# A change to a kernel

A Trainium2 kernel in raw Bass. Each change is traced through the code before it is run; then its result is given, and at the end why.

## The inputs

From the reference program:

~~~python
D_MODEL = 1024
BATCH = 1
SEQ = 512
DEPTH = 2
DEC_BATCH = 8
DEC_SEQ = 1
PAST_LEN = 256
PAGE_SIZE = 128
D_PLE = 256
N_AB_LAYERS = (DEPTH + 1) // 2
N_C_LAYERS = DEPTH // 2
H_A = 8
HD_A = 64
D_A = H_A * HD_A
D_B = D_MODEL - D_A
CONV_B = 3
D_RNN = D_MODEL
N_BLK_C = 8
BS_C = D_RNN // N_BLK_C
CONV_C = 4
LRU_C = 8.0
D_FF = 2816
Q_BLOCK = 128
N_NORMS = 7
EPS = 1e-6
NEG = -1e30
D_IN_AB = 3 * D_A + H_A + 3 * D_B
AB_SPLITS = (D_A, 2 * D_A, 3 * D_A, 3 * D_A + H_A, 3 * D_A + H_A + D_B, 3 * D_A + H_A + 2 * D_B)
kernel_name = 'fox_conv_rglru_hybrid_step'
~~~

The reference program's inputs, by name, type and shape:

~~~text
x_prompt: float32 [1, 512, 1024]
x_sample: float32 [8, 1, 1024]
p_prompt: float32 [2, 1, 512, 256]
p_sample: float32 [2, 8, 1, 256]
cache_k: float32 [20, 1, 128, 8, 64]
cache_v: float32 [20, 1, 128, 8, 64]
cache_logf: float32 [20, 1, 128, 8]
state_conv_b: float32 [8, 1, 2, 512]
state_conv_c: float32 [8, 1, 3, 1024]
state_h_c: float32 [8, 1, 1024]
page_table: int32 [8, 2]
norms: float32 [2, 7, 1024]
ffn1_wi: float32 [2, 1024, 5632]
ffn1_wo: float32 [2, 2816, 1024]
ffn2_wi: float32 [2, 1024, 5632]
ffn2_wo: float32 [2, 2816, 1024]
ple_w_pe: float32 [2, 256, 1024]
ple_w_pg: float32 [2, 1024, 1024]
ab_w_in: float32 [1, 1024, 3080]
ab_b_f: float32 [1, 8]
ab_conv_w: float32 [1, 3, 512]
ab_w_out: float32 [1, 1024, 1024]
c_w_in: float32 [1, 1024, 2048]
c_conv_w: float32 [1, 4, 1024]
c_conv_b: float32 [1, 1024]
c_w_rg: float32 [1, 8, 128, 128]
c_b_rg: float32 [1, 1024]
c_w_ig: float32 [1, 8, 128, 128]
c_b_ig: float32 [1, 1024]
c_lam: float32 [1, 1024]
c_w_out: float32 [1, 1024, 1024]
~~~

## The kernel

This version passes the check below. Parts that the changes do not touch are left out, as marked.

~~~python
import math
from contextlib import ExitStack
import numpy as np
import concourse.bass as bass
from concourse import mybir
F32 = mybir.dt.float32
F32R = mybir.dt.float32r
I32 = mybir.dt.int32
ALU = mybir.AluOpType
ACT = mybir.ActivationFunctionType
AXX = mybir.AxisListType.X
P = 128
D = 1024
KC = D // P
SEQ, DEC = 512, 8
TOK = SEQ + DEC
HALF = TOK // 2
# ... lines 18 to 24 stand in the diff
CB, CC = 3, 4
# ... lines 26 to 28 left out
PAST = PAGES * PAGE
BH = DEC * HEADS
NN = 7
EPS = 1e-6
NEG = -1e30
# ... lines 34 to 40 stand in the diff
_at = 0
for _name, _n in (("norm", DEPTH * NN * KC), ("bf", 1), ("convb_w", CB * AC), ("convc_w", CC * KC),
# ... lines 43 to 54 left out
C_TILES = [("xr", 4), ("gates", 0), ("xr", 5), ("gates", 1), ("xr", 6), ("gates", 2), ("xr", 7), ("gates", 3),
           ("gt", 2), ("gates", 4), ("gt", 3), ("gates", 5), ("gt", 4), ("gates", 6), ("gt", 5), ("gates", 7),
# ... lines 57 to 74 stand in the diff
            js = [self.job[name] for name in names]
            for j, a in zip(js, [self.acc[j] for j in js[1:] + js[:1]]):
                self.acc[j] = a
        self.turn = [self.acc[:j].count(a) for j, a in enumerate(self.acc)]
# ... lines 79 to 85 stand in the diff
    pl = Plan()
    def first_group(s, units):
# ... lines 88 to 94 left out
        pl.add_job(f"{s}.first1.1", units[1])
        pl.add_job(f"{s}.first2.1", units[2])
# ... lines 97 to 104 stand in the diff
        pl.add_job(f"{s}.out0")
        pl.add_job(f"{s}.out1", f"{s}.out0")
        for pair in LAST_PAIRS:
            pl.add_job(f"{s}.{pair}.0")
        pl.add_job(f"{s + 1}.post0")
        for pair in LAST_PAIRS:
# ... lines 111 to 131 stand in the diff
            pl.add_unit(f"{s}.pe{m}", ("ple_w_pe", layer, 0, PLE_K, [col(m, 4)]))
# ... lines 133 to 139 left out
        pl.add_job(f"{s}.gate6")
        pl.add_job(f"{s}.gate7", f"{s}.gate6")
        embed(4)
        if s + 1 < SUBS:
            pl.early[len(pl.units)] = f"{s}.gate6"
    def ab(s):
        w = ("ab_w_in", 0, 0, KC)
        f0 = 3 * D_A
        gate0, c0, x0 = (f0 + HEADS + n * D_A for n in range(3))
# ... lines 149 to 204 left out
        for unit, job in (("xr6", "xr4"), ("gt2", "xr6"), ("gt4", "gt2"), ("gt6", "gt4"), ("out2", "gt6"),
                          ("out4", "gt7")):
            pl.early[pl.unit[f"{s}.{unit}"]] = f"{s}.{job}"
    for layer in range(DEPTH):
# ... lines 209 to 213 left out
PLAN = make_plan()
S_AB, S_C = 1, 5
# ... lines 216 to 220 left out
HALVED = PLAN.unit[f"{S_C}.out6"]
def trunk(nc, weights, params_d, const_d, x_d, p_d, kpages_d, vpages_d, lfpages_d, table_d,
# ... lines 223 to 230 stand in the diff
        def sb(name, shape, dt=F32):
            return ctx.enter_context(nc.sbuf_tensor(name, shape, dt))
        def sem(name):
            return ctx.enter_context(nc.semaphore(name))
        def overlay(*groups):
            made, most = [], 0
            for group in groups:
                with ExitStack() as own:
                    made += [own.enter_context(nc.sbuf_tensor(n, s, dt)) for n, s, dt in group]
                    most = max(most, sum(4 * math.prod(s[1:]) for _, s, _ in group))
            sb("under_" + groups[0][0][0], [P, (most + 63) // 4])
            return made
# ... lines 243 to 251 stand in the diff
        mean_of = sb("mean_of", [P, P])
        one = sb("one", [P, 1])
        eps = sb("eps", [P, 1])
        table_use = sb("table_use", [P, 1])
        rs_pre = sb("rs_pre", [P, TOK])
        rs_post = sb("rs_post", [P, TOK])
        xsum = sb("xsum", [P, TOK])
        ysum = sb("ysum", [P, TOK])
# ... lines 260 to 266 stand in the diff
        y, ring, v_tok, xi = overlay(
# ... lines 268 to 280 stand in the diff
             ("conv", [P, AC, TOK], F32), ("sc", [P, QB, SEQ], F32), ("pt", [P, QB, SEQ], F32),
# ... lines 282 to 299 left out
        def par(name, i=0, n=1, parts=P):
            at = PARAMS[name][0] + i
            return params[0:parts, at:at + n]
# ... lines 303 to 306 left out
        def pre_gain(s, c):
            return gain(s, (0, 2, 4, 6)[s % 4], c)
# ... lines 309 to 314 left out
        def cols(ap, half):
            return ap[:, half * HALF:(half + 1) * HALF]
        def two(ap):
            return ap.rearrange("p (a n) -> p a n", a=2)
        def half_of(ap, half):
            return ap[:, :, half * HALF:(half + 1) * HALF]
# ... lines 321 to 324 left out
        def acc_of(name):
            return acc[PLAN.acc[J[name]]]
# ... lines 327 to 336 left out
        def tile_of(j):
# ... lines 338 to 348 stand in the diff
        hi_ready, lo_ready = sem("hi_ready"), sem("lo_ready")
        acc_ready = sem("acc_ready")
        drained = [sem(f"drained{i}") for i in range(ACCS)]
        consts_made = sem("consts_made")
        half_made, nl_act, nl_made = sem("half_made"), sem("nl_act"), sem("nl_made")
# ... lines 354 to 359 left out
        silu_ready, h_ready = sem("silu_ready"), sem("h_ready")
        hidh_ready, hidl_ready = sem("hidh_ready"), sem("hidl_ready")
# ... lines 362 to 378 left out
        swapped_loaded = [sem(f"swapped_loaded{c}") for c in range(AC)]
# ... lines 380 to 386 stand in the diff
            j = J[name_or_j] if isinstance(name_or_j, str) else name_or_j
            eng.wait_ge(acc_ready, j + 1)
        def wait_drained(eng, name):
            eng.wait_ge(drained[PLAN.acc[J[name]]], PLAN.turn[J[name]] + 1)
        def drains(ins, name):
            ins.then_inc(drained[PLAN.acc[J[name]]], 1)
# ... lines 393 to 406 left out
        def wait_first(eng, s, i):
            for half in range(2):
                wait_drained(eng, f"{s}.first{i // 2}.{half}")
        @block.sync
        def _(sp):
# ... lines 412 to 418 stand in the diff
                    if i == 0 and n == 0:
                        sp.dma_start(params[:, gains], params_d[:, gains]).then_inc(in_gains, 16)
                    c = 2 * i + n
# ... lines 422 to 432 stand in the diff
            sp.wait_ge(y_stored, 16 * KC)
        @block.gpsimd
        def _(pool):
# ... lines 436 to 545 left out
        def _(act):
            order = [0]
            def chained(ins):
                order[0] += 1
                ins.then_inc(act_order, 1)
# ... lines 551 to 565 stand in the diff
                nc.scalar.activation(w_hi[n][:, part], raw(n)[:, part], ACT.Copy)\
                    .then_inc(quarter_hi if i < 3 else hi_ready, 1)
# ... lines 568 to 653 left out
            def hidden(s, j):
                g, up = gu_of(s, j)[:, 0, :], gu_of(s, j)[:, 1, :]
                if s == 0 and j == 0:
                    done(f"{s}.u0")
                if s % 4 and j < 3:
                    wait_first(act, s, 2 * j)
                else:
                    wait_drained(act, f"{s}.g{j}")
# ... lines 662 to 669 stand in the diff
                    wait_job(act, f"{POSTS[POSTS.index(s + 1) - 1]}.post1")
                nc.scalar.activation(ysq[1] if m else ysum[:, :], y[:, m, :], ACT.Square).then_inc(ysq_ready, 1)
            def square_pair(s, pair):
                n = LAST_PAIRS.index(pair[:5]) + 3 * int(pair[-1])
                wait_drained(act, f"{s}.{pair}")
# ... lines 675 to 681 left out
            def out_squares(s):
# ... lines 683 to 689 left out
                done(f"{s}.out23.0")
# ... lines 691 to 702 stand in the diff
                chained(nc.scalar.activation(xsq[0][0:HEADS, :], t[0][0:HEADS, :], ACT.Abs))
                nc.scalar.activation(xsq[1][0:HEADS, :], xsq[0][0:HEADS, :], ACT.Exp, scale=-1.0).then_inc(f_exp, 1)
                act.wait_ge(in_params, 16)
# ... lines 706 to 884 left out
        def _(dve):
            order = [0]
            def chained(ins):
                order[0] += 1
                ins.then_inc(dve_order, 1)
                dve.wait_ge(dve_order, order[0])
# ... lines 891 to 906 stand in the diff
# ... lines 907 to 1115 left out
            def scaled(out, name):
                wait_job(dve, name)
                drains(nc.vector.tensor_tensor(two(out), tile_of(J[name]), two(rs_pre[:, :]), ALU.mult), name)
            def hidden(s, j):
# ... lines 1120 to 1126 stand in the diff
                else:
                    if s == 0 and j == 0:
                        done(f"{s}.u0")
                    scaled(g, f"{s}.g{j}")
# ... lines 1131 to 1136 stand in the diff
                dve.wait_ge(h_ready, tile)
# ... lines 1138 to 1143 stand in the diff
                out = half_of(y[:, at:at + 2, :], half)
                wait_job(dve, name)
                drains(nc.vector.tensor_tensor(out, tile_of(J[name]), out, ALU.add) if IS_FFN(s) else
# ... lines 1147 to 1171 left out
            def old_taps():
                state = par("state_c", 0, KC * (CC - 1) * DEC).rearrange("p (c j b) -> p c j b", c=KC, j=CC - 1)
                w = lambda j: par("convc_w", j * KC, KC).unsqueeze(2).broadcast_to([P, KC, DEC])
                product = t[0][:, 0:KC * DEC].rearrange("p (c b) -> p c b", c=KC)
                chained(nc.vector.tensor_tensor(state[:, :, 0, :], state[:, :, 0, :], w(0), ALU.mult))
                for j in range(1, CC - 1):
# ... lines 1178 to 1199 stand in the diff
                    name = f"{s}.dec_s{i}"
# ... lines 1201 to 1203 left out
                    if i == STEPS - 1:
                        chained(ins)
                        ins = nc.vector.tensor_tensor(dtmp[:, :], acc_of(name)[0:BH, 1, 0:DEC], same_b, ALU.mult)
# ... lines 1207 to 1253 left out
                def softmax(h):
                    for qb in range(QB):
# ... lines 1256 to 1263 left out
                        ins = nc.vector.scalar_tensor_tensor(
# ... lines 1265 to 1509 left out
        def _(pe):
            def claim(j):
                if PLAN.turn[j]:
                    pe.wait_ge(drained[PLAN.acc[j]], PLAN.turn[j])
                return acc[PLAN.acc[j]]
            def chunk(a, slot, at, hi, lo, first, last, width=P):
                for n, (w, m) in enumerate(((w_hi, hi), (w_hi, lo), (w_lo, hi))):
                    for half in range(2):
                        ins = nc.tensor.matmul(a[0:width, half, 0:HALF], w[slot][:, at:at + width],
                                               m[:, half * HALF:(half + 1) * HALF],
                                               start=first and n == 0, stop=last and n == 2)
                return ins
# ... lines 1522 to 1524 left out
            def tile(name, n, ks, at, inp, wait=None, width=P, after=None):
                j = J[name]
                a = claim(j)
# ... lines 1528 to 1534 stand in the diff
            def wait_unit(n):
                pe.wait_ge(lo_ready, n + 1)
            def pair(s, names, unit, ks=KC, tiles=2, inp=None):
                n = U[f"{s}.{unit}"]
                wait_unit(n)
                for i, name in enumerate(names):
                    tile(f"{s}.{name}", n, ks, lambda c: (c * tiles + i) * P, inp or act_in)
            def k_outer(jobs, units, inp, wait_hi, wait_lo, chunks=range(KC), before_last=lambda: None):
                accs = [claim(j) for j in jobs]
                def product(n, c, w, part, start, stop):
# ... lines 1545 to 1551 stand in the diff
                    unit = units[n // 2]
# ... lines 1553 to 1587 left out
            def half_pair(name, unit, half, inp, wait_hi=None, wait_lo=None, before=None):
# ... lines 1589 to 1593 left out
                for c in range(KC):
# ... lines 1595 to 1599 left out
                    hi, lo = cols(hi, half), cols(lo, half)
                    for k, (w, part, wait) in enumerate(((w_hi, hi, wait_hi), (w_lo, hi, None), (w_hi, lo, wait_lo))):
                        if wait is not None:
# ... lines 1603 to 1609 stand in the diff
                n = U[f"{s}.out2"]
# ... lines 1611 to 1629 left out
            def begin_whole(s):
# ... lines 1631 to 1643 left out
                if s:
# ... lines 1645 to 1669 stand in the diff
                accs = [claim(J[f"{s}.out0"]), claim(J[f"{s}.out1"])]
                wait_unit(n)
                def halves(i, w, part, start, stop):
# ... lines 1673 to 1686 stand in the diff
                for kind, i in order:
                    hi, lo = inp(chunks[i])
# ... lines 1689 to 1858 left out
            def recurrent(s):
                begin(s, "xr0")
                for kind, c in C_TILES:
                    n = U[f"{s}.{'ri' if kind == 'gates' else kind}{c // 2 * 2}"]
                    wait_unit(n)
                    if kind == "gates":
# ... lines 1865 to 1871 stand in the diff
# ... lines 1872 to 1890 left out
def kernel(**inputs):
# ... lines 1892 to 1902 left out
    stream = np.empty(PLAN.size, f32)
    for _, at, size, (array, layer, k0, ks, ranges) in PLAN.units:
# ... lines 1905 to 1907 left out
    blocks = {
        "norm": by_chunk(a["norms"]),
        "bf": np.concatenate([a["ab_b_f"][0], np.zeros(P - HEADS, f32)]),
        "convb_w": by_chunk(a["ab_conv_w"][0]), "convc_w": by_chunk(a["c_conv_w"][0]),
        "convc_b": by_chunk(a["c_conv_b"][0]), "b_rg": by_chunk(a["c_b_rg"][0]),
        "b_ig": by_chunk(a["c_b_ig"][0]), "lam": by_chunk(a["c_lam"][0]),
# ... lines 1914 to 1938 left out
    for name, value in host.items():
        value = np.ascontiguousarray(value)
        arrays[f"in_{name}"] = value
        args.append(nc.dram_tensor(f"in_{name}", value.shape, mybir.dt.from_np(value.dtype), kind="ExternalInput").ap())
# ... lines 1943 to 1962 left out
~~~

## The check

Each version is built for the chip and then run in the instruction-level simulator with its race detector on. The run must end, and the outputs must be finite and agree with the reference within bounds. A version can fail by a data race, a semaphore race, a deadlock, NaN or inf, wrong values, a read of memory that it has not written, or a refusal by the build. The simulator fills memory that was never written with NaN and refuses most reads of bytes that still belong to an earlier tile. The race detector takes semaphore waits and drains, with what follows from them, as order. Queue order serves between TensorE's matmuls and transposes, except in the row-tile case below; on another engine it does not order a compute instruction's write after an earlier compute instruction's read, whatever the distance. It also counts as data races, when nothing orders them, two engines on one PSUM bank and 32-partition quadrant, reads included; two matmuls from different row tiles of one tiling mode into one bank and quadrant; and two Pool instructions in which different Q7 cores both read or both write the same 16 partitions, the cores being counted from each operand's start partition. A wait on an engine's compute instruction covers its earlier compute instructions. Most reads of SBUF or PSUM bytes last written under another tensor's name are refused, padding included.

## Change 1, to the kernel above

~~~diff
--- before.py
+++ after.py
@@ -18,7 +18,8 @@
 DEPTH = 2
 D_FF = 2816
 FT = D_FF // P
-HID = (14, FT - 14)
+PHASES = ((0, 7), (7, 14), (14, FT))
+ROWS = max(b - a for a, b in PHASES)
 HEADS, HD = 8, 64
 AC = HEADS * HD // P
 D_A = HEADS * HD
@@ -34,7 +35,11 @@
 QB = SEQ // P
 ACCS = 4
 UNIT = 2048
-SLOTS = 3
+ARENA = 3 * UNIT
+QUAD = 2 * P
+SUMS = 7 * QUAD
+LOADS = 5
+FORMS = 6
 RING = 4
 STEPS = DEC * PAGES // RING
 PARAMS = {}
@@ -57,18 +62,32 @@
            ("gt", 6), ("gt", 7)]
 LAST_PAIRS = ("out23", "out45", "out67")
 SUBS = 4 * DEPTH
+FIRST_SUM = lambda s: 6 if s % 4 else 5
 class Plan:
     def __init__(self):
         self.job, self.units, self.unit, self.last_of, self.early, self.size = {}, [], {}, {}, {}, 0
+        self.loads, self.top, self.last_of_sums = [], 0, {}
     def add_job(self, name, unit=None):
         self.job[name] = len(self.job)
         if unit is not None:
             self.last_of[unit] = name
     def add_unit(self, name, what):
-        size = what[3] * sum(b - a for a, b in what[4])
-        self.unit[name] = len(self.units)
-        self.units.append((name, self.size, size, what))
-        self.size += P * size
+        self.place(name, [what], UNIT)
+    def place(self, name, pieces, span):
+        start = -(-self.top // UNIT) * UNIT if span == UNIT else self.top
+        if start + span > ARENA:
+            start = 0
+        self.top = start + span
+        sizes = [what[3] * sum(b - a for a, b in what[4]) for what in pieces]
+        self.unit[name] = len(self.loads)
+        self.loads.append((name, self.size, sum(sizes), start, span, len(pieces)))
+        for what, size in zip(pieces, sizes):
+            self.units.append((name, self.size, size, what))
+            self.size += P * size
+    def blockers(self, n):
+        at, span = self.loads[n][3:5]
+        return [m for m in range(max(0, n - 8), n)
+                if self.loads[m][3] < at + span and at < self.loads[m][3] + self.loads[m][4]]
     def share_accs(self, turned):
         self.acc = [j % ACCS for j in range(len(self.job))]
         for names in turned:
@@ -79,7 +98,7 @@
     def refills(self):
         split_at = {self.unit[u] + 2: job for u, job in self.last_of.items()}
         split_at.update(self.early)
-        return {split_at[n]: n for n in range(2, len(self.units))}
+        return {split_at[n]: n for n in range(2, len(self.loads)) if n in split_at}
 def col(i, n=1):
     return (i * P, (i + n) * P)
 def make_plan():
@@ -97,8 +116,9 @@
         pl.early[pl.unit[units[2]]] = f"{s}.first0.0"
     def out_tiles(s, what, ks):
         for m in range(KC):
-            pl.add_unit(f"{s}.part{m}", (*what, 0, ks, [col(m)]))
-            pl.add_job(f"{s}.part{m}", f"{s}.part{m}")
+            if m % 2 == 0:
+                pl.add_unit(f"{s}.part{ks[0]}.{m}", (*what, ks[0], ks[1] - ks[0], [col(m, 2)]))
+            pl.add_job(f"{s}.part{ks[0]}.{m}", f"{s}.part{ks[0]}.{m - 1}" if m % 2 else None)
     def out_pairs(s, what, k0=0):
         for m in range(0, KC, 2):
             pl.add_unit(f"{s}.out{m}", (*what, k0, KC, [col(m, 2)]))
@@ -111,21 +131,33 @@
             pl.add_job(f"{s}.{pair}.1", f"{s}.out{pair[3]}")
         pl.early[pl.unit[f"{s}.out6"]] = f"{s}.out23.0"
     def ffn(s, name, layer):
-        for half, k0 in enumerate((0, HID[0])):
-            for j in range(k0, k0 + HID[half]):
-                pl.add_unit(f"{s}.in{j}", (name + "_wi", layer, 0, KC, [col(j), col(FT + j)]))
-            j0 = k0
-            if half == 0 and s % 4:
+        w = (name + "_wi", layer)
+        for a, b in PHASES:
+            for j in range(a, b):
+                if j < FIRST_SUM(s):
+                    pl.add_unit(f"{s}.in{j}", (*w, 0, KC, [col(j), col(FT + j)]))
+                else:
+                    pl.place(f"{s}.sums{j}", [(*w, 6, 2, [col(j)]), (*w, 4, 2, [col(j)]),
+                                              (*w, 6, 2, [col(FT + j)]), (*w, 4, 2, [col(FT + j)])], SUMS)
+                    pl.place(f"{s}.plain{j}", [(*w, 0, 4, [col(j), col(FT + j)])], UNIT // 2)
+            j0 = a
+            if a == 0 and s % 4:
                 first_group(s, [f"{s}.in0", f"{s}.in1", f"{s}.in2"])
                 j0 = 3
-            for j in range(j0, k0 + HID[half]):
+            for j in range(j0, b):
+                if j >= FIRST_SUM(s):
+                    for part in "abc":
+                        pl.add_job(f"{s}.{part}{j}")
+                    pl.add_job(f"{s}.d{j}")
+                    pl.last_of_sums[f"{s}.plain{j}"] = f"{s}.d{j}"
+                    continue
                 if j == 0:
                     pl.add_job(f"{s}.pre")
                 pl.add_job(f"{s}.g{j}")
                 pl.add_job(f"{s}.u{j}", f"{s}.in{j}")
-            if half == 0:
-                out_tiles(s, (name + "_wo", layer), HID[0])
-        out_pairs(s, (name + "_wo", layer), HID[0])
+            if b < FT:
+                out_tiles(s, (name + "_wo", layer), (a, b))
+        out_pairs(s, (name + "_wo", layer), PHASES[-1][0])
     def ple(s, layer):
         gate = lambda m: pl.add_unit(f"{s}.gate{m}", ("ple_w_pg", layer, 0, KC, [col(m, 2)]))
         def embed(m):
@@ -223,8 +255,11 @@
           y_o, k_o, v_o, logf_o, cx_o, cbstate_o, xr_o, ccstate_o, h_o):
     J, U = PLAN.job, PLAN.unit
     REFILL = PLAN.refills()
-    n_units = len(PLAN.units)
-    last_job = [J[PLAN.last_of[name]] for name, *_ in PLAN.units]
+    n_units = len(PLAN.loads)
+    is_sums = lambda n: PLAN.loads[n][4] == SUMS
+    sums_count = lambda n: sum(is_sums(m) for m in range(n + 1))
+    last_job = [None if is_sums(n) else J[{**PLAN.last_of, **PLAN.last_of_sums}[PLAN.loads[n][0]]]
+                for n in range(n_units)]
     ch_rows = nc.dram_tensor("ch_rows", (HEADS, SEQ), F32, kind="Internal").ap()
     ctx = ExitStack()
     with ctx:
@@ -243,9 +278,10 @@
         x = sb("x", [P, KC, TOK])
         act_hi = sb("act_hi", [P, KC, TOK], F32R)
         act_lo = sb("act_lo", [P, KC, TOK], F32R)
-        w_hi = [sb(f"w_hi{i}", [P, UNIT], F32R) for i in range(SLOTS)]
-        w_raw, w_lo = zip(*(overlay([(f"raw{i}", [P, UNIT], F32)], [(f"w_lo{i}", [P, UNIT], F32R)])
-                            for i in range(SLOTS)))
+        hi_arena = sb("w_hi", [P, ARENA], F32R)
+        raw_arena, lo_arena = overlay([("raw", [P, ARENA], F32)], [("w_lo", [P, ARENA], F32R)])
+        w_hi, w_raw, w_lo = ([m[:, at:at + span] for _, _, _, at, span, _ in PLAN.loads]
+                             for m in (hi_arena, raw_arena, lo_arena))
         params = sb("params", [P, N_PARAMS])
         half_norm = sb("half_norm", [P, DEPTH * NN * KC])
         const = sb("const", [P, N_CONST])
@@ -260,7 +296,8 @@
         xsq = [sb(f"xsq{i}", [P, TOK]) for i in range(2)]
         ysq_both = sb("ysq", [P, 2, TOK])
         ysq = [ysq_both[:, i, :] for i in range(2)]
-        t = [sb(f"t{i}", [P, TOK]) for i in range(2)]
+        t_both = sb("t", [P, 2 * TOK])
+        t = [t_both[:, i * TOK:(i + 1) * TOK] for i in range(2)]
         lru = sb("lru", [P, 4 * KC])
         xr_tail = sb("xr_tail", [P, KC, CC - 1 + DEC])
         h_tail = sb("h_tail", [P, KC, 1 + DEC])
@@ -268,13 +305,15 @@
             [("y", [P, KC, TOK], F32)],
             [("ring", [P, RING, D_A], F32), ("v_tok", [P, QB, D_A], F32)],
             [("xi", [P, KC, TOK], F32)])
-        (hid_hi, hid_lo, gu0, gu1,
+        (hid_hi, hid_lo, gu0, gu1, form_hi, form_lo, _, form_raw,
          p_raw, p_hi, p_lo, sig,
          q, k, v, conv, sc, pt, ckb, logf, ch, cq, nmx, den, rden, cx_tail,
          qbd, kqbd, sT, dlf, dch, ds, dsn, pT, onew, dnmx, dden, dtmp,
          lru_a, lru_v, gt, xc_hi, xc_lo) = overlay(
-            [("hid_hi", [P, HID[0], TOK], F32R), ("hid_lo", [P, HID[0], TOK], F32R),
-             ("gu0", [P, 2, TOK], F32), ("gu1", [P, 2, TOK], F32)],
+            [("hid_hi", [P, ROWS, TOK], F32R), ("hid_lo", [P, ROWS, TOK], F32R),
+             ("gu0", [P, 2, TOK], F32), ("gu1", [P, 2, TOK], F32),
+             ("form_hi", [P, FORMS, TOK], F32R), ("form_lo", [P, FORMS, TOK], F32R)],
+            [("under_form_lo", [P, 2 * ROWS + 4 + FORMS, TOK], F32), ("form_raw", [P, FORMS, TOK], F32)],
             [("p_raw", [P, PLE_K, TOK], F32), ("p_hi", [P, PLE_K, TOK], F32R), ("p_lo", [P, PLE_K, TOK], F32R),
              ("sig", [P, KC, TOK], F32)],
             [("q", [P, AC, TOK], F32), ("k", [P, AC, TOK], F32), ("v", [P, AC, TOK], F32),
@@ -338,11 +377,13 @@
             return acc[PLAN.acc[j]][:, :, 0:HALF]
         in_x = [sem(f"in_x{c}") for c in range(KC)]
         in_gains, in_params, in_const, in_table = (sem(n) for n in ("in_gains", "in_params", "in_const", "in_table"))
-        raw_loaded = [sem(f"raw_loaded{i}") for i in range(SLOTS)]
+        raw_loaded = [sem(f"raw_loaded{i}") for i in range(LOADS)]
         quarter_loaded = [[sem(f"quarter_loaded{n}_{i}") for i in range(3)] + [raw_loaded[n]] for n in range(2)]
         quarter_hi, quarter_lo = sem("quarter_hi"), sem("quarter_lo")
         half_hi, half_lo = sem("half_hi"), sem("half_lo")
         p_loaded = sem("p_loaded")
+        sums_made, sums_used = sem("sums_made"), sem("sums_used")
+        form_made, formh_ready, forml_ready = sem("form_made"), sem("formh_ready"), sem("forml_ready")
         ring_loaded = sem("ring_loaded")
         spare_loaded = sem("spare_loaded")
         lf_loaded = sem("lf_loaded")
@@ -380,7 +421,23 @@
         dve_order, act_order = sem("dve_order"), sem("act_order")
         block = ctx.enter_context(nc.Block())
         def raw(n, size=UNIT):
-            return w_raw[n % SLOTS][:, 0:size]
+            return w_raw[n][:, 0:size]
+        def wait_raw(eng, n):
+            eng.wait_ge(raw_loaded[n % LOADS], 16 * (n // LOADS + 1))
+        def split_size(n):
+            return SUMS if is_sums(n) else PLAN.loads[n][2]
+        def quad(n, i, count=1):
+            return w_raw[n][:, i * QUAD:(i + count) * QUAD]
+        def blocks(c, half):
+            return half_of(y[:, c:c + 2, :], half)
+        def form_of(i):
+            if i < FORMS:
+                return form_hi[:, i, :], form_lo[:, i, :]
+            return act_hi[:, 4, :], act_lo[:, 4, :]
+        def row_of(j):
+            return j - max(a for a, b in PHASES if a <= j)
+        def form_count(s, n):
+            return 11 * (s // 2) + n
         def gu_of(s, j):
             return gu[j] if s % 4 and j < 3 else gu[(j - 3) % 2 if s % 4 else j % 2]
         def wait_job(eng, name_or_j):
@@ -412,7 +469,7 @@
             gains = slice(*(PARAMS["norm"][0] + i for i in (0, DEPTH * NN * KC)))
             for i in range(4):
                 for n in range(2):
-                    at, size = PLAN.units[n][1:3]
+                    at, size = PLAN.loads[n][1:3]
                     part = slice(i * size // 4, (i + 1) * size // 4)
                     sp.dma_start(raw(n)[:, part], weights[at:at + P * size].rearrange("(p n) -> p n", p=P)[:, part])\
                         .then_inc(quarter_loaded[n][i], 16)
@@ -422,11 +479,17 @@
                     sp.dma_start(x[:, c, :], x_d[:, c, :]).then_inc(in_x[c], 16)
             sp.dma_start(params[:, gains.stop:], params_d[:, gains.stop:]).then_inc(in_params, 16)
             for n in range(2, n_units):
-                at, size = PLAN.units[n][1:3]
-                if n >= SLOTS:
-                    sp.wait_ge(acc_ready, last_job[n - SLOTS] + 1)
-                sp.dma_start(raw(n, size), weights[at:at + P * size].rearrange("(p n) -> p n", p=P))\
-                    .then_inc(raw_loaded[n % SLOTS], 16)
+                at, size, pieces = PLAN.loads[n][1], PLAN.loads[n][2], PLAN.loads[n][5]
+                before = PLAN.blockers(n)
+                jobs = [last_job[m] for m in before if not is_sums(m)]
+                if jobs:
+                    sp.wait_ge(acc_ready, max(jobs) + 1)
+                sums = [m for m in before if is_sums(m)]
+                if sums:
+                    sp.wait_ge(sums_used, sums_count(max(sums)))
+                sp.dma_start(raw(n, size).rearrange("p (q n) -> p q n", q=pieces),
+                             weights[at:at + P * size].rearrange("(q p n) -> p q n", q=pieces, p=P))\
+                    .then_inc(raw_loaded[n % LOADS], 16)
             for m in range(KC):
                 sp.wait_ge(ple_x, KC * (DEPTH - 1) + m + 1)
                 sp.dma_start(y_o[:, m, :], x[:, m, :]).then_inc(y_stored, 16)
@@ -551,15 +614,17 @@
                 act.wait_ge(act_order, order[0])
             def done(name):
                 if name in REFILL:
-                    n = REFILL[name]
-                    size = PLAN.units[n][2]
-                    act.wait_ge(raw_loaded[n % SLOTS], 16 * (n // SLOTS + 1))
-                    at = 0
-                    if n == HALVED:
-                        at = size // 2
-                        nc.scalar.activation(w_hi[n % SLOTS][:, 0:at], raw(n, at), ACT.Copy).then_inc(half_hi, 1)
-                    nc.scalar.activation(w_hi[n % SLOTS][:, at:size], raw(n, size)[:, at:size], ACT.Copy)\
-                        .then_inc(hi_ready, 1)
+                    split(REFILL[name])
+            def split(n):
+                size = split_size(n)
+                wait_raw(act, n)
+                if is_sums(n):
+                    act.wait_ge(sums_made, sums_count(n))
+                at = 0
+                if n == HALVED:
+                    at = size // 2
+                    nc.scalar.activation(w_hi[n][:, 0:at], raw(n, at), ACT.Copy).then_inc(half_hi, 1)
+                nc.scalar.activation(w_hi[n][:, at:size], raw(n, size)[:, at:size], ACT.Copy).then_inc(hi_ready, 1)
             def split_quarter(n, i):
                 part = slice(i * UNIT // 4, (i + 1) * UNIT // 4)
                 act.wait_ge(quarter_loaded[n][i], 16)
@@ -662,8 +727,34 @@
                 nc.scalar.activation(g, g, ACT.Silu).then_inc(silu_ready, 1)
                 if s or j:
                     done(f"{s}.u{j}")
+                if j == FIRST_SUM(s) - 1:
+                    last_forms(s)
                 act.wait_ge(h_ready, FT * (s // 2) + j + 1)
-                nc.scalar.activation(hid_hi[:, j if j < HID[0] else j - HID[0], :], up, ACT.Copy).then_inc(hidh_ready, 1)
+                nc.scalar.activation(hid_hi[:, row_of(j), :], up, ACT.Copy).then_inc(hidh_ready, 1)
+            def forms(s):
+                for n, (made, i, raw_form) in enumerate((
+                        (1, 3, blocks(4, 0)), (2, 0, two(form_raw[:, 0, :])), (3, 1, two(form_raw[:, 1, :])),
+                        (4, 2, two(form_raw[:, 2, :])), (1, 4, blocks(6, 0)), (1, 5, blocks(6, 1)))):
+                    act.wait_ge(form_made, 5 * (s // 2) + made)
+                    nc.scalar.activation(two(form_hi[:, i, :]), raw_form, ACT.Copy).then_inc(formh_ready, 1)
+            def last_forms(s):
+                wait_job(act, f"{s}.u{FIRST_SUM(s) - 1}")
+                act.wait_ge(form_made, 5 * (s // 2) + 5)
+                nc.scalar.activation(act_hi[:, 4, :], y[:, 4, :], ACT.Copy).then_inc(formh_ready, 1)
+                for c in range(4):
+                    nc.scalar.activation(act_hi[:, c, :], y[:, c, :], ACT.Copy).then_inc(formh_ready, 1)
+            def sum_hid_hi(s, j):
+                act.wait_ge(h_ready, FT * (s // 2) + j + 1)
+                nc.scalar.activation(hid_hi[:, row_of(j), :], gu_of(s, j)[:, 1, :], ACT.Copy).then_inc(hidh_ready, 1)
+            def sum_hidden(s, j, previous):
+                if previous:
+                    sum_hid_hi(s, j - 1)
+                n = U[f"{s}.sums{j}"] + 2
+                split(n)
+                split(n + 1)
+                g = gu_of(s, j)[:, 0, :]
+                wait_drained(act, f"{s}.c{j}")
+                nc.scalar.activation(g, g, ACT.Silu).then_inc(silu_ready, 1)
             def squares(s, m):
                 wait_drained(act, f"{s}.out{m}")
                 if POSTS.index(s + 1):
@@ -691,12 +782,18 @@
                 square_pair(s, "out45.0")
                 square_pair(s, "out67.0")
             def ffn(s):
-                for j in range(HID[0]):
-                    hidden(s, j)
-                for m in range(KC):
-                    done(f"{s}.part{m}")
-                for j in range(HID[0], FT):
-                    hidden(s, j)
+                for a, b in PHASES:
+                    for j in range(a, b):
+                        if j >= FIRST_SUM(s):
+                            sum_hidden(s, j, j > max(a, FIRST_SUM(s)))
+                            continue
+                        hidden(s, j)
+                        if j == FIRST_SUM(s) - 4:
+                            forms(s)
+                    sum_hid_hi(s, b - 1)
+                    if b < FT:
+                        for m in range(KC):
+                            done(f"{s}.part{a}.{m}")
                 out_squares(s)
             def attention(s):
                 act.wait_ge(f_z, 1)
@@ -891,16 +988,34 @@
             def done(name):
                 if name in REFILL:
                     n = REFILL[name]
-                    size = PLAN.units[n][2]
-                    at = 0
-                    if n == HALVED:
-                        at = size // 2
-                        dve.wait_ge(half_hi, 1)
-                        nc.vector.tensor_tensor(w_lo[n % SLOTS][:, 0:at], raw(n, at),
-                                                w_hi[n % SLOTS][:, 0:at].bitcast(F32), ALU.subtract).then_inc(half_lo, 1)
-                    dve.wait_ge(hi_ready, n + 1)
-                    nc.vector.tensor_tensor(w_lo[n % SLOTS][:, at:size], raw(n, size)[:, at:size],
-                                            w_hi[n % SLOTS][:, at:size].bitcast(F32), ALU.subtract).then_inc(lo_ready, 1)
+                    if is_sums(n):
+                        two_sums(n)
+                        third_sum(n)
+                        fourth_sum(n)
+                    split_low(n)
+            def started(ins):
+                order[0] += 1
+                ins.then_inc(dve_order, 1)
+                return order[0]
+            def two_sums(n):
+                wait_raw(dve, n)
+                pairs = lambda ap: ap.rearrange("p (a n) -> p a n", a=2)
+                chained(nc.vector.tensor_tensor(pairs(quad(n, 4, 2)), pairs(quad(n, 1, 2)),
+                                                quad(n, 3).unsqueeze(1).broadcast_to([P, 2, QUAD]), ALU.add))
+            def third_sum(n):
+                chained(nc.vector.tensor_tensor(quad(n, 6), quad(n, 5), quad(n, 1), ALU.add))
+            def fourth_sum(n):
+                nc.vector.tensor_tensor(quad(n, 3), quad(n, 6), quad(n, 0), ALU.add).then_inc(sums_made, 1)
+            def split_low(n):
+                size, at = split_size(n), 0
+                if n == HALVED:
+                    at = size // 2
+                    dve.wait_ge(half_hi, 1)
+                    nc.vector.tensor_tensor(w_lo[n][:, 0:at], raw(n, at),
+                                            w_hi[n][:, 0:at].bitcast(F32), ALU.subtract).then_inc(half_lo, 1)
+                dve.wait_ge(hi_ready, n + 1)
+                nc.vector.tensor_tensor(w_lo[n][:, at:size], raw(n, size)[:, at:size],
+                                        w_hi[n][:, at:size].bitcast(F32), ALU.subtract).then_inc(lo_ready, 1)
             def log1p(e, parts, tmp, between=lambda: None):
                 a, b = tmp
                 chained(nc.vector.tensor_scalar(a, e, 2.0, None, ALU.add))
@@ -1120,7 +1235,7 @@
                 both_out = gu_of(s, j)
                 g, up = both_out[:, 0, :], both_out[:, 1, :]
                 tile = FT * (s // 2) + j + 1
-                row = j if j < HID[0] else j - HID[0]
+                row = row_of(j)
                 if s % 4 and j < 3:
                     for i in (2 * j, 2 * j + 1):
                         wait_first(dve, s, i)
@@ -1131,6 +1246,8 @@
                     scaled(up, f"{s}.u{j}")
                     if s or j:
                         done(f"{s}.u{j}")
+                    if j == FIRST_SUM(s) - 1:
+                        last_forms(s)
                     wait_drained(dve, f"{s}.u{j}")
                 dve.wait_ge(silu_ready, tile)
                 nc.vector.tensor_tensor(up, up, g, ALU.mult).then_inc(h_ready, 1)
@@ -1138,6 +1255,89 @@
                 dve.wait_ge(hidh_ready, tile)
                 nc.vector.tensor_tensor(hid_lo[:, row, :], up, hid_hi[:, row, :].bitcast(F32), ALU.subtract)\
                     .then_inc(hidl_ready, 1)
+            def stream(s, chunks):
+                for c in chunks:
+                    ins = nc.vector.scalar_tensor_tensor(out=y[:, c, :], in0=x[:, c, :], scalar=pre_gain(s, c),
+                                                         in1=rs_pre[:, :], op0=ALU.mult, op1=ALU.mult)
+                if chunks[-1] == KC - 1:
+                    ins.then_inc(form_made, 1)
+            def differences(s):
+                made = 5 * (s // 2)
+                n1, t3, n2 = (two(form_raw[:, i, :]) for i in range(3))
+                dve.wait_ge(form_made, made + 1)
+                nc.vector.tensor_tensor(n1, blocks(4, 0), blocks(4, 1), ALU.subtract).then_inc(form_made, 1)
+                nc.vector.tensor_tensor(t3, blocks(6, 1), blocks(4, 1), ALU.subtract).then_inc(form_made, 1)
+                dve.wait_ge(form_made, made + 2)
+                nc.vector.scalar_tensor_tensor(out=n2, in0=n1, scalar=-1.0, in1=blocks(6, 1),
+                                               op0=ALU.mult, op1=ALU.subtract).then_inc(form_made, 1)
+            def low_form(s, n, out, raw_form, hi):
+                dve.wait_ge(formh_ready, form_count(s, n + 1))
+                nc.vector.tensor_tensor(out, raw_form, hi.bitcast(F32), ALU.subtract).then_inc(forml_ready, 1)
+            def first_low(s):
+                low_form(s, 0, two(form_lo[:, 3, :]), blocks(4, 0), two(form_hi[:, 3, :]))
+                made = 5 * (s // 2) + 4
+                dve.wait_ge(form_made, made)
+                dve.wait_ge(forml_ready, form_count(s, 1))
+                nc.vector.tensor_tensor(two(y[:, 4, :]), two(form_raw[:, 2, :]), blocks(6, 0), ALU.add)\
+                    .then_inc(form_made, 1)
+                dve.wait_ge(form_made, made + 1)
+            def difference_lows(s):
+                for i in range(3):
+                    low_form(s, 1 + i, form_lo[:, i, :], form_raw[:, i, :], form_hi[:, i, :])
+            def block_lows(s):
+                for i in range(2):
+                    low_form(s, 4 + i, two(form_lo[:, 4 + i, :]), blocks(6, i), two(form_hi[:, 4 + i, :]))
+            def last_forms(s):
+                low_form(s, 6, act_lo[:, 4, :], y[:, 4, :], act_hi[:, 4, :])
+                for c in range(4):
+                    low_form(s, 7 + c, act_lo[:, c, :], y[:, c, :], act_hi[:, c, :])
+            def sum_halves(s, j):
+                return [t_both[:, i * HALF:(i + 1) * HALF] for i in range(4)]
+            def last_sums(s, j):
+                up = gu_of(s, j)[:, 1, :]
+                wait_job(dve, f"{s}.d{j}")
+                wait_drained(dve, f"{s}.a{j}")
+                drains(nc.vector.tensor_tensor(two(up), tile_of(J[f"{s}.d{j}"]), two(t_both[:, TOK:2 * TOK]),
+                                               ALU.subtract), f"{s}.d{j}")
+            def sum_product(s, j):
+                g, up = gu_of(s, j)[:, 0, :], gu_of(s, j)[:, 1, :]
+                wait_drained(dve, f"{s}.d{j}")
+                dve.wait_ge(silu_ready, FT * (s // 2) + j + 1)
+                nc.vector.tensor_tensor(up, up, g, ALU.mult).then_inc(h_ready, 1)
+            def sum_low(s, j):
+                tile = FT * (s // 2) + j + 1
+                dve.wait_ge(h_ready, tile)
+                dve.wait_ge(hidh_ready, tile)
+                row = row_of(j)
+                nc.vector.tensor_tensor(hid_lo[:, row, :], gu_of(s, j)[:, 1, :], hid_hi[:, row, :].bitcast(F32),
+                                        ALU.subtract).then_inc(hidl_ready, 1)
+            def sum_hidden(s, j, previous):
+                n = U[f"{s}.sums{j}"] + 2
+                a, b, c = (acc_of(f"{s}.{part}{j}")[:, :, 0:HALF] for part in "abc")
+                g = gu_of(s, j)[:, 0, :]
+                u2, u4, u3, v = sum_halves(s, j)
+                if previous:
+                    last_sums(s, j - 1)
+                if is_sums(n):
+                    two_sums(n)
+                if previous:
+                    sum_product(s, j - 1)
+                if is_sums(n):
+                    third_sum(n)
+                    fourth_sum(n)
+                wait_job(dve, f"{s}.b{j}")
+                chained(nc.vector.tensor_tensor(u2, b[:, 0, :], b[:, 1, :], ALU.add))
+                mark = started(nc.vector.tensor_tensor(two(t_both[:, HALF:3 * HALF]), a,
+                                                       u2.unsqueeze(1).broadcast_to([P, 2, HALF]), ALU.add))
+                if previous:
+                    sum_low(s, j - 1)
+                dve.wait_ge(dve_order, mark)
+                drains(nc.vector.tensor_tensor(v, a[:, 0, :], u3, ALU.add), f"{s}.a{j}")
+                split_low(n)
+                wait_job(dve, f"{s}.c{j}")
+                drains(nc.vector.tensor_tensor(cols(g, 0), b[:, 0, :], c[:, 0, :], ALU.add), f"{s}.b{j}")
+                drains(nc.vector.tensor_tensor(cols(g, 1), c[:, 1, :], u4, ALU.add), f"{s}.c{j}")
+                split_low(n + 1)
             def out_pair(s, pair):
                 name = f"{s}.{pair}"
                 half, at = int(pair[-1]), int(pair[3])
@@ -1178,22 +1378,40 @@
                     chained(nc.vector.tensor_tensor(product, state[:, :, j, :], w(j), ALU.mult))
                     chained(nc.vector.tensor_tensor(state[:, :, 0, :], state[:, :, 0, :], product, ALU.add))
             def ffn(s):
-                for j in range(HID[0]):
-                    hidden(s, j)
-                    if s == 0 and j == 6:
-                        dve.wait_ge(in_params, 16)
-                        nc.vector.tensor_scalar(half_norm[:, :], par("norm", 0, DEPTH * NN * KC), 0.5, None, ALU.mult)\
-                            .then_inc(half_made, 1)
-                        old_taps()
-                    if s == S_AB + 1 and j == 6:
-                        decay_rates()
-                for m in range(KC):
-                    name = f"{s}.part{m}"
-                    wait_job(dve, name)
-                    drains(nc.vector.tensor_copy(two(y[:, m, :]), tile_of(J[name])), name)
-                    done(name)
-                for j in range(HID[0], FT):
-                    hidden(s, j)
+                begun = FIRST_SUM(s) - 4
+                prepare = {begun: [lambda: stream(s, range(0, 4))], begun + 1: [lambda: stream(s, range(4, KC))],
+                           begun + 2: [lambda: differences(s), lambda: first_low(s)],
+                           begun + 3: []}
+                for a, b in PHASES:
+                    for j in range(a, b):
+                        if j >= FIRST_SUM(s):
+                            sum_hidden(s, j, j > max(a, FIRST_SUM(s)))
+                            continue
+                        if j == begun + 3:
+                            difference_lows(s)
+                            block_lows(s)
+                        hidden(s, j)
+                        for step in prepare.get(j, []):
+                            step()
+                    last_sums(s, b - 1)
+                    sum_product(s, b - 1)
+                    sum_low(s, b - 1)
+                    if b == FT:
+                        continue
+                    for m in range(KC):
+                        name = f"{s}.part{a}.{m}"
+                        out = two(y[:, m, :])
+                        wait_job(dve, name)
+                        drains(nc.vector.tensor_copy(out, tile_of(J[name])) if a == 0 else
+                               nc.vector.tensor_tensor(out, tile_of(J[name]), out, ALU.add), name)
+                        done(name)
+                        if s == 0 and a == 0 and m == 2:
+                            dve.wait_ge(in_params, 16)
+                            nc.vector.tensor_scalar(half_norm[:, :], par("norm", 0, DEPTH * NN * KC), 0.5, None,
+                                                    ALU.mult).then_inc(half_made, 1)
+                            old_taps()
+                        if s == S_AB + 1 and a == 0 and m == 2:
+                            decay_rates()
                 outputs(s)
             def attention(s):
                 def key_scores(i):
@@ -1528,7 +1746,7 @@
                 for c in range(ks):
                     if wait is not None:
                         wait(c)
-                    ins = chunk(a, n % SLOTS, at(c), *inp(c), c == 0, c == ks - 1, width)
+                    ins = chunk(a, n, at(c), *inp(c), c == 0, c == ks - 1, width)
                     if after is not None:
                         after(c)
                 ins.then_inc(acc_ready, 1)
@@ -1545,7 +1763,7 @@
                     unit = units[n // 2]
                     at = (2 * c + n % 2) * P
                     for half in range(2):
-                        ins = nc.tensor.matmul(accs[n][:, half, 0:HALF], w[unit % SLOTS][:, at:at + P],
+                        ins = nc.tensor.matmul(accs[n][:, half, 0:HALF], w[unit][:, at:at + P],
                                                part[:, half * HALF:(half + 1) * HALF], start=start, stop=stop)
                     return ins
                 def wait_split(c, n, quarter, ready):
@@ -1603,7 +1821,7 @@
                             wait(c)
                         for n in range(2):
                             at = (2 * c + n) * P
-                            ins = nc.tensor.matmul(accs[:, n, 0:HALF], w[unit % SLOTS][:, at:at + P], part,
+                            ins = nc.tensor.matmul(accs[:, n, 0:HALF], w[unit][:, at:at + P], part,
                                                    start=c == 0 and k == 0, stop=c == KC - 1 and k == 2)
                 ins.then_inc(acc_ready, 1)
             def last_pairs(s, inp, begun=0):
@@ -1645,25 +1863,67 @@
                     wait_unit(n + 1)
                     tile(f"{s}.g1", n + 1, KC, lambda c: 2 * c * P, act_in)
                 tile(f"{s}.u1", n + 1, KC, lambda c: (2 * c + 1) * P, act_in)
+            def sum_pair(s, j):
+                n = U[f"{s}.sums{j}"]
+                wait_unit(n)
+                def seven(out, at, form, ready, stop):
+                    if j == FIRST_SUM(s):
+                        pe.wait_ge(forml_ready, form_count(s, ready))
+                    hi, lo = (two(m) for m in form_of(form))
+                    for k, (w, m) in enumerate(((w_hi, hi), (w_hi, lo), (w_lo, hi))):
+                        for i in range(2):
+                            ins = nc.tensor.matmul(out, w[n][:, at * QUAD + i * P:at * QUAD + (i + 1) * P], m[:, i, :],
+                                                   start=k == 0 and i == 0, stop=stop and k == 2 and i == 1)
+                    return ins
+                def plain(out, m, half, start):
+                    for c in range(4):
+                        if j == FIRST_SUM(s) and start is None:
+                            pe.wait_ge(forml_ready, form_count(s, 8 + c))
+                        at = (2 * c + m) * P
+                        for k, (w, part) in enumerate(((w_hi, act_hi), (w_hi, act_lo), (w_lo, act_hi))):
+                            ins = nc.tensor.matmul(out, w[n + 1][:, at:at + P], cols(part[:, c, :], half),
+                                                   start=bool(start) and c == 0 and k == 0, stop=c == 3 and k == 2)
+                    return ins
+                a = claim(J[f"{s}.a{j}"])
+                seven(a[:, 0, 0:HALF], 5, 0, 2, True)
+                seven(a[:, 1, 0:HALF], 4, 1, 3, True).then_inc(acc_ready, 1)
+                b = claim(J[f"{s}.b{j}"])
+                seven(b[:, 1, 0:HALF], 6, 2, 4, True)
+                seven(b[:, 0, 0:HALF], 1, 3, 4, True).then_inc(acc_ready, 1)
+                c = claim(J[f"{s}.c{j}"])
+                seven(c[:, 0, 0:HALF], 0, 4, 5, False)
+                seven(c[:, 1, 0:HALF], 3, 5, 6, False)
+                d = claim(J[f"{s}.d{j}"])
+                seven(d[:, 0, 0:HALF], 2, 6, 7, False).then_inc(sums_used, 1)
+                wait_unit(n + 1)
+                plain(c[:, 0, 0:HALF], 0, 0, None)
+                plain(c[:, 1, 0:HALF], 0, 1, False).then_inc(acc_ready, 1)
+                plain(d[:, 0, 0:HALF], 1, 0, False)
+                plain(d[:, 1, 0:HALF], 1, 1, True).then_inc(acc_ready, 1)
             def ffn(s):
                 if s % 4:
                     begin(s, "in0")
                 else:
                     begin_whole(s)
-                for j in range(3 if s % 4 else 2, HID[0]):
+                for j in range(3 if s % 4 else 2, FIRST_SUM(s)):
                     pair(s, [f"g{j}", f"u{j}"], f"in{j}")
                 inp = parts(hid_hi, hid_lo)
                 hidden_ready = lambda k0: lambda c: pe.wait_ge(hidl_ready, FT * (s // 2) + k0 + c + 1)
-                for m in range(KC):
-                    n = U[f"{s}.part{m}"]
-                    wait_unit(n)
-                    tile(f"{s}.part{m}", n, HID[0], lambda c: c * P, inp, wait=None if m else hidden_ready(0))
-                for j in range(HID[0], FT):
-                    pair(s, [f"g{j}", f"u{j}"], f"in{j}")
+                for a, b in PHASES:
+                    for j in range(max(a, FIRST_SUM(s)), b):
+                        sum_pair(s, j)
+                    if b == FT:
+                        continue
+                    for m in range(KC):
+                        n = U[f"{s}.part{a}.{m // 2 * 2}"]
+                        wait_unit(n)
+                        tile(f"{s}.part{a}.{m}", n, b - a, lambda c: (2 * c + m % 2) * P, inp,
+                             wait=None if m else hidden_ready(a))
                 n = U[f"{s}.out0"]
                 wait_unit(n)
                 for m in range(2):
-                    tile(f"{s}.out{m}", n, KC, lambda c: (2 * c + m) * P, inp, wait=None if m else hidden_ready(HID[0]))
+                    tile(f"{s}.out{m}", n, KC, lambda c: (2 * c + m) * P, inp,
+                         wait=None if m else hidden_ready(PHASES[-1][0]))
                 last_pairs(s, inp)
             def mixer_out(s, n0, chunks, order, inp=act_in):
                 n = U[f"{s}.out0"]
@@ -1673,14 +1933,14 @@
                     c = chunks[i]
                     for m in range(2):
                         for half in range(2):
-                            ins = nc.tensor.matmul(accs[m][:, half, 0:HALF], w[n % SLOTS][:, (2 * c + m) * P:][:, 0:P],
+                            ins = nc.tensor.matmul(accs[m][:, half, 0:HALF], w[n][:, (2 * c + m) * P:][:, 0:P],
                                                    cols(part, half), start=start, stop=stop)
                         if stop:
                             ins.then_inc(acc_ready, 1)
                 def third(i, w, part, start, stop):
                     c = chunks[i]
                     for m in range(2):
-                        ins = nc.tensor.matmul(accs[2][:, m, 0:HALF], w[(n + 1) % SLOTS][:, (2 * c + m) * P:][:, 0:P],
+                        ins = nc.tensor.matmul(accs[2][:, m, 0:HALF], w[n + 1][:, (2 * c + m) * P:][:, 0:P],
                                                cols(part, 0), start=start, stop=stop)
                     if stop:
                         ins.then_inc(acc_ready, 1)
@@ -1865,7 +2125,7 @@
                         pe.wait_ge(xcl_ready, c + 1)
                         for i, gate in enumerate("ri"):
                             a = claim(J[f"{s}.{gate}{c}"])
-                            chunk(a, n % SLOTS, (2 * (c % 2) + i) * P, xc_hi[:, c % 4, :], xc_lo[:, c % 4, :], True, True)\
+                            chunk(a, n, (2 * (c % 2) + i) * P, xc_hi[:, c % 4, :], xc_lo[:, c % 4, :], True, True)\
                                 .then_inc(acc_ready, 1)
                     else:
                         tile(f"{s}.{kind}{c}", n, KC, lambda k: (2 * k + c % 2) * P, act_in)
~~~

### Trace

1. Hunks in order.
 - Constants: PHASES (0,7),(7,14),(14,22); ROWS 8; ARENA 6144; QUAD 256; SUMS 1792; LOADS 5; FORMS 6; FIRST_SUM 5 or 6.
 - Plan: `place`, `blockers`, paired part units, jobs a/b/c/d, refills with `if n in split_at`.
 - Buffers: one arena each for w_hi and raw/w_lo; t_both; smaller hid; form_hi, form_lo, form_raw.
 - Semaphores: raw_loaded x5, sums_made, sums_used, form_made, formh_ready, forml_ready.
 - SP: waits on blockers, multi-piece DMA.
 - ACT: `split`, `forms`, `last_forms`, `sum_hidden`, new ffn loop.
 - DVE: quad sums, `stream`, `differences`, the low forms, `sum_hidden`, new ffn loop.
 - PE: indices by load, `sum_pair`, part tiles by phase.

2. Arena placement, s=0. in0..in4 start at 0, 2048, 4096, 0, 2048. sums5 is 4096..5888, plain5 0..1024, sums6 1024..2816, plain6 2816..3840, part0.0 4096..6144, part0.2 0..2048. Later sums7 is 0..1792, plain7 1792..2816, sums8 2816..4608, plain8 4608..5632. Can load n+5 share raw_loaded with an unfinished load n? Four loads fill the arena, and an overlapping load waits on `acc_ready` or `sums_used`, which follow the splits and so the landed data. Closed.

3. Split order against hi_ready. u3 splits sums5, u4 plain5, sum_hidden(5) sums6 and plain6, sum_hidden(6) part0.0 and part0.2, part0.1 splits part0.4, and part0.5 and part0.7 split sums7 and plain7. Order is load order, as `hi_ready >= n+1` needs. The last phase ends with sum_hidden(21) splitting out0 and out2.

4. Does a split ahead wait on a job that needs it? In sum_hidden(13), part7.2 (0..2048) overlaps sums13 and plain13, so its DMA waits for d13. PE reaches d13 with only the drains of group 12 and lo_ready of plain13, both done earlier. No cycle there.

5. Quads. The DMA writes 4 pieces of 256 columns, quads 0..3. `two_sums` makes q4=q1+q3 and q5=q2+q3, then q6=q5+q1 and q3=q6+q0, with chained waits and sums_made. All are written under raw before ACT reads 1792 columns. Closed.

6. Algebra. With q1=g5, q0=g7, q3=u5, q2=u7 and forms x50-x51, x71-x51, x51-x50-x71, x50, x70, x71, x51-x50-x71+x70: g1 = c1+a0+b0+b1 = g5·x51+g7·x71. u0 = d0-(a1+b0+b1) = u5·x50+u7·x70. u1 = d1-v = u5·x51+u7·x71. Right.

7. Space of the overlay. Old hid 28 rows plus gu 4 = 32 rows of 2080 bytes; new 16+4+6+6 = 32 rows. form_raw sits after 26 rows, exactly on form_lo, and `difference_lows` subtracts in place elementwise. No growth there.

8. Counts. form_made rises by stream 1, differences 3, first_low 1 = 5. formh_ready rises 6+5 = 11, forml_ready 1+3+2+5 = 11, matching `5 * (s // 2)` and `11 * (s // 2)`.

9. Where are the forms issued on ACT relative to DVE? ACT's ffn runs `hidden(s, j)` and then `if j == FIRST_SUM(s) - 4: forms(s)`. At s=0 FIRST_SUM is 5, so forms(0) follows hidden(0,1) and precedes hidden(0,2). Its first trip is (made 1, form 3): `act.wait_ge(form_made, 5 * (s // 2) + made)`, i.e. form_made >= 1.

10. Who raises form_made first? Only `stream`, and only `if chunks[-1] == KC - 1`. With begun = 1, prepare[1] is stream(0..3), whose last chunk is 3, so no increment. prepare[2] is stream(4..7), which increments. The steps run after `hidden(s, j)`, so the first increment comes after DVE's whole hidden(0,2). The other increments in differences and first_low come at j=3, later still.

11. Can DVE finish hidden(0,2) without ACT's hidden(0,2)? It scales g2 and u2, reaches its split, which waits for ACT's `hi_ready`, and behind that has `dve.wait_ge(silu_ready, tile)` with tile = 22·0+2+1 = 3. It is outside the branches. silu_ready is incremented once per tile in the printed ACT lines: `nc.scalar.activation(g, g, ACT.Silu).then_inc(silu_ready, 1)`. After hidden(0,0) and hidden(0,1) it is 2; the third comes from hidden(0,2), behind forms(0) on the same ACT queue. DVE also waits for hidh_ready >= 3, likewise raised by ACT's hidden(0,2).

12. Could an earlier increment rescue it? form_made starts unused at s=0, and no PE or Pool line shown touches it. The Trainium skill's overview describes each engine as having its own instruction stream, synchronised by semaphores. ACT sits at form_made >= 1 with value 0; DVE sits in its split of in4 at hi_ready >= 5 with value 4. The cycle is closed: ACT waits for DVE's stream, DVE waits for ACT's split in hidden(0,2). PE then stalls on `lo_ready` for in4, and SP on acc_ready.

13. The s=2 case has the same shape: FIRST_SUM 6, forms after hidden 2, stream increment after hidden 3. It is never reached.

14. Other places. PE's `seven` waits 2,3,4,4,5,6,7 match the low-form order 3,0,1,2,4,5,6, and plain waits 8..11 match chunks 0..3. The overwrite of act_hi chunk 4 is guarded by the wait on u4. y chunk 4 is overwritten only after formh_ready 1, form_made 4 and forml_ready 1. None of these fails before step 12.

15. Weighing: the ACT/DVE cycle in the first ffn, at tile 2, holds on every schedule, since both queues are in order and the waits are fixed. No race or wrong value found comes before it. The forecast is a hang in the first sublayer.

Verdict before the run: it deadlocks (chance of passing: 4 in 100).

### Result

The version was refused by the build.

~~~text
AssertionError: tensor_tensor: in0 and in1 cannot both be in PSUM; an instruction reads at most one non-scalar input from PSUM (copy one to SBUF first)
  line 981, in trunk: @block.vector
  line 1726, in _: {S_AB: attention, S_C: recurrent}.get(s, ffn if IS_FFN(s) else ple)(s)
  line 1388, in ffn: sum_hidden(s, j, j > max(a, FIRST_SUM(s)))
  line 1329, in sum_hidden: chained(nc.vector.tensor_tensor(u2, b[:, 0, :], b[:, 1, :], ALU.add))
~~~

## Trying a fix

The message refuses `tensor_tensor` because `in0` and `in1` are both PSUM; its last line, 1329, is the `u2` add in DVE's `sum_hidden`, reading `b[:, 0, :]` and `b[:, 1, :]` of one accumulator. The change added it, and the same slip in the `cols(g, 0)` add of `b[:, 0, :]` and `c[:, 0, :]`. The `a + u2`, `v`, `u4` and `d` operations pair PSUM with `t_both`. One SBUF copy of `b[:, 0, :]` serves both adds. `cols(g, 0)` can hold it: that buffer's previous tile was passed by DVE's waits on `silu_ready` and `h_ready`. Separately, steps 9 to 12 hold: `forms` after ACT's tile 1 awaits work behind DVE's tile 2. Its later waits need `differences`, after tile `FIRST_SUM(s) - 2`, so `forms` belongs after that tile.

~~~diff
--- before.py
+++ after.py
@@ -789,5 +789,5 @@
                             continue
                         hidden(s, j)
-                        if j == FIRST_SUM(s) - 4:
+                        if j == FIRST_SUM(s) - 2:
                             forms(s)
                     sum_hid_hi(s, b - 1)
@@ -1327,5 +1327,6 @@
                     fourth_sum(n)
                 wait_job(dve, f"{s}.b{j}")
-                chained(nc.vector.tensor_tensor(u2, b[:, 0, :], b[:, 1, :], ALU.add))
+                chained(nc.vector.tensor_copy(cols(g, 0), b[:, 0, :]))
+                chained(nc.vector.tensor_tensor(u2, cols(g, 0), b[:, 1, :], ALU.add))
                 mark = started(nc.vector.tensor_tensor(two(t_both[:, HALF:3 * HALF]), a,
                                                        u2.unsqueeze(1).broadcast_to([P, 2, HALF]), ALU.add))
@@ -1336,5 +1337,5 @@
                 split_low(n)
                 wait_job(dve, f"{s}.c{j}")
-                drains(nc.vector.tensor_tensor(cols(g, 0), b[:, 0, :], c[:, 0, :], ALU.add), f"{s}.b{j}")
+                drains(nc.vector.tensor_tensor(cols(g, 0), cols(g, 0), c[:, 0, :], ALU.add), f"{s}.b{j}")
                 drains(nc.vector.tensor_tensor(cols(g, 1), c[:, 1, :], u4, ALU.add), f"{s}.c{j}")
                 split_low(n + 1)
~~~

Each sum now reads at most one PSUM operand, and the chained copy orders the reuse of `cols(g, 0)`. No buffer or drain count changes. ACT reaches `forms` after tile 3 at s=0 or 4 at s=2, when DVE can run `differences` and `first_low` without another Silu; `difference_lows` then finds all six high forms coming. The remaining risk is a race or stale tensor name in the large, never simulated change, especially where `stream` meets left-out uses of `y`. Chance of passing: 70 in 100.

The patched version deadlocked.

~~~text
DeadlockException: Deadlock detected!
simulate(): machine quiescent with 37 timeline(s) still parked — deadlock:
  core 0 I-1425: parked on SemWait { wait: SyncWait { sync_type: semaphore, id: 191, ant_name: Some("tail_ready"), wait_mode: sem_ge_imm, wait_value: Some(8), wait_reg: None }, receive_overhead_ns: 8 }
  core 0 I-17465: parked on DeviceAcquire { device: Engine { engine: PE, component: WAIT_STAGE }, role: OTHER, parts: DeviceParts { mask: 65535, mode: 0 } }
  core 0 I-17465: parked on SemWait { wait: SyncWait { sync_type: semaphore, id: 139, ant_name: Some("drained0"), wait_mode: sem_ge_imm, wait_value: Some(79), wait_reg: None }, receive_overhead_ns: 29 }
  core 0 I-17466: parked on DeviceAcquire { device: Engine { engine: PE, component: WAIT_STAGE }, role: OTHER, parts: DeviceParts { mask: 65535, mode: 0 } }
[cut]
~~~

### A second try, on top of the first

The run shows the first fault gone; a deadlock it hid now shows. PE is parked on `drained0` at 79, and `tail_ready` waits for 8; the rest is cut. With `ACCS` 4, 79 turns lie near job 316, likely around sub-layers 3 and 4. There `ple` sets `early[len(pl.units)]` for the load following it. The change made `refills` and `U` count `loads`, while each `sums` load adds four `units`. Sub-layers 0 and 2 hold 17 and 16 of them, so the key is 33 times 3, or 99, too high. ACT and DVE at `3.gate6` then take a load likely in sub-layer 6, whose DMA needs later jobs; undrained accumulators stop PE. The key must be `len(pl.loads)`, which also restores the next load's early split. Other printed keys use `pl.unit`.

~~~diff
--- before.py
+++ after.py
@@ -174,5 +174,5 @@
         embed(4)
         if s + 1 < SUBS:
-            pl.early[len(pl.units)] = f"{s}.gate6"
+            pl.early[len(pl.loads)] = f"{s}.gate6"
     def ab(s):
         w = ("ab_w_in", 0, 0, KC)
~~~

The key now names the first load of sub-layer 4, so `3.gate6` splits the next load in order. Its arena place belongs to the load three earlier, whose last job precedes `3.gate6`, as before the change. No count or space changes. The remaining risks are a left-out use of `pl.units`, a race found only after a completed run, and precision of the new sums. Chance of passing: 80 in 100.

The patched version passed the check.

The passing run confirms the three repairs together: one PSUM input per add, `forms` moved, and a key counted in loads. It was not run on a chip. It cures the faults and keeps the change, adding one VectorE copy in each call of `sum_hidden` and moving `forms` two hidden tiles later. The `forms` hunk was never tested alone. That the stray key fell in sub-layer 6 was a guess at left-out lines, which no run shows.

## Why change 1 failed

A VectorE instruction may take at most one tensor input from PSUM. The build states the rule for `tensor_tensor`, and the Trainium skill's PSUM page gives the same limit for VectorE. Before the change, the printed hidden-tile and output lines gave an instruction one accumulator: `scaled` multiplied it by `rs_pre`, and the `part` tiles were copied to `y`. Sums between halves of accumulators are new.

A second rule decides the later deadlock: an index must count the list that its readers count. `refills` looks `early` up by load, and a load of sums is one entry in `loads` but four in `units`. While the two lists had equal lengths, `len(pl.units)` named the next load.

A third rule covers `forms`: an engine must not wait for work that the other engine issues only after a wait on the first engine's own later instruction.

On a chip. The build refuses this version, so no program exists and nothing reaches a chip.

The trace in hindsight. No step checked operand memories. Step 6 went over these sums only as algebra, assuming that any sum of accumulators could be issued. The printed line `a, b, c = (acc_of(f"{s}.{part}{j}")[:, :, 0:HALF] for part in "abc")` beside `b[:, 0, :], b[:, 1, :]` shows two PSUM inputs.

Steps 9 to 12 found a cycle of a different kind, and they hold on the printed lines. A build refusal comes before any run, so the ranking in step 15 was wrong. The patched version moves `forms` and ran to the end; no run kept `forms` in its old place.

Step 3 declared the split order sound from the first sublayer. It missed `pl.early[len(pl.units)]` in `ple`, where units now outnumber loads. The deadlock of the first try and the pass after that one line changed bear this out.

To carry over. Where a change adds VectorE arithmetic on matmul accumulators, mark each tensor input as SBUF or PSUM before tracing semaphores; a `tensor_tensor` with both in PSUM is refused at build, ahead of any hang. Where it splits one list into two, check which list each `len(...)` used as a key should count.
